# A change to a kernel

A Trainium2 kernel in raw Bass. Each change is traced through the code before it is run; then its result is given, and at the end why.

## The inputs

From the reference program:

~~~python
D_MODEL = 1024
BATCH = 1
SEQ = 512
DEPTH = 2
GRID_W = 64
CTX_LEN = 256
EPS = 1e-6
CONV_DIM = 512
CONV_WIDTH = 31
MLSTM_HEADS = 4
MLSTM_QK = 64
MLSTM_V = 128
MLSTM_CHUNK = 64
AB_SIZES = (CONV_DIM, CONV_DIM, MLSTM_HEADS * MLSTM_QK, MLSTM_HEADS * MLSTM_QK,
            MLSTM_HEADS * MLSTM_V, MLSTM_HEADS * MLSTM_V, 4 * MLSTM_HEADS)
AB_IN = sum(AB_SIZES)
AB_OUT = CONV_DIM + MLSTM_HEADS * MLSTM_V
MLA_HEADS = 16
MLA_Q_LORA = 512
MLA_KV_LORA = 256
MLA_NOPE = 64
MLA_ROPE = 32
MLA_V = 64
MLA_QK = MLA_NOPE + MLA_ROPE
MLA_IN = MLA_Q_LORA + MLA_KV_LORA + MLA_ROPE
ROPE_BASE = 10000.0
ATTN_BLOCK = 128
FFN_DIM = 2816
FFN_CONV_WIDTH = 3
DA_HEADS = 4
DA_HEAD_DIM = 64
DA_V_DIM = 2 * DA_HEAD_DIM
DA_QK = 2 * DA_HEADS * DA_HEAD_DIM
DA_WIDTH = DA_HEADS * DA_V_DIM
DIL_GROUPS = ((128, 1), (512, 4), (2048, 16))
DB_HEADS = 8
DB_HEAD_DIM = 64
DB_WIDTH = DB_HEADS * DB_HEAD_DIM
N_BRANCH = 2
FFN_HIDDEN = -(-8 * D_MODEL // (3 * 256)) * 256
Q_BLOCK = 128
def setup_inputs(seed=0):
    out = dict(first_inputs(seed))
    for name, value in second_inputs(seed + 1).items():
        if name != "x":
            out[name + "_2"] = value
    return out
def setup_inputs(seed=0):
    import zlib
    import numpy as np
    out = dict(_drawn_inputs(seed))
    spreads = {}
    factors = {'ab_ln_b': 4.162,
     'mla_q_norm': 8.0,
     'mla_q_gain': 8.0,
     'mla_k_gain': 8.0,
     'ffn_conv_b': 4.343}
    for name, (base, spread) in spreads.items():
        noise = np.random.default_rng([zlib.crc32(name.encode()), seed]).standard_normal(out[name].shape)
        drawn = base * np.exp(spread * noise) if base else spread * noise
        out[name] = jnp.asarray(drawn.astype(out[name].dtype))
    for name, factor in factors.items():
        out[name] = (out[name] * factor).astype(out[name].dtype)
    return out
~~~

## The kernel

This version passes the check below. Parts that the changes do not touch are left out, as marked.

~~~python
from contextlib import ExitStack
import concourse.bass as bass
import numpy as np
from concourse import mybir
F32 = mybir.dt.float32
F32R = mybir.dt.float32r
ACT = mybir.ActivationFunctionType
ALU = mybir.AluOpType
AX_X = mybir.AxisListType.X
P = 128
D = 1024
KD = D // P
T, C = 512, 256
TC = T + C
SLOTS = 3
LN_EXP = "natural_log_exp_and_others"
EPS = 1e-6
SUBLN_EPS = 1e-5
NEG = -1e30
HEADS_M, QK_M, V_M = 4, 64, 128
TAPS = 31
CT = 4
# ... lines 23 to 26 left out
LAYERS = 2
# ... lines 28 to 56 left out
G_GLU = [_take(2 * CT), _take(2 * CT)]
G_QKVO = [_take(13), _take(13)]
G_ABOUT = [_take(KD), _take(KD)]
# ... lines 60 to 72 left out
ADA_M = 6 * KD
ADA_G = 16
ADA_FIRST = KD
_cols = {}
# ... lines 77 to 82 left out
    _cols[_name] = _nc
    _nc += _n
N_PCOL = _nc
CM = {n: i * P for i, n in enumerate(("ident", "ones", "upto", "from", "mask_f", "mask_b", "flip"))}
N_CM = len(CM) * P
NORMS = ["mix_lat", "mix_ctx", "ln_lat", "ln_ctx", "ffn_lat", "ffn_ctx", "mla_lat", "mla_ctx", "cq", "ckv_lat", "ckv_ctx", "mla_ffn"]
NORMS += [f"{w}{l}" for l in range(LAYERS) for w in ("mixpre", "mixpost", "ffnpre", "ffnpost")]
_k = {"ln_lat": CT, "ln_ctx": CT, "cq": 4, "ckv_ctx": 2, "ckv_lat": 2}
N_KT = [_k.get(n, KD) for n in NORMS]
N_BASE = [sum(N_KT[:i]) for i in range(len(NORMS))]
N_OUT = [sum(k for k, n in zip(N_KT[:i], NORMS) if "post" not in n) for i in range(len(NORMS))]
ARENA = 13300
def program(nc, stream, ada, xT, cT, cond, lam, pcol, cmat, trope, brope, bmask, out):
    with ExitStack() as ctx:
        def sb(name, shape, dt=F32):
            return ctx.enter_context(nc.sbuf_tensor(name, shape, dt))
        def sem(name):
            return ctx.enter_context(nc.semaphore(name))
        x = sb("x", [P, KD, T])
        xc = sb("xc", [P, KD, C])
        with nc.sbuf_tensor("under", [P, 4, KD * T], F32) as under:
# ... lines 104 to 108 left out
        pc = sb("pc", [P, N_PCOL])
        cm = sb("cm", [P, N_CM])
        mod = sb("mod", [P, LAYERS * ADA_M, 2])
        attA, attP, attT = sb("attA", [P, 2, TC]), sb("attP", [P, 2, TC]), sb("attT", [P, 2, TC])
        hsum = sb("hsum", [P, 6, P])
        small = sb("small", [P, 512])
# ... lines 115 to 118 left out
        with nc.sbuf_tensor("arena", [P, ARENA], F32) as arena:
# ... lines 120 to 123 left out
        pB = ctx.enter_context(nc.psum_tensor("pB", [P, 1024], F32))
        pB2 = ctx.enter_context(nc.psum_tensor("pB2", [P, 512], F32))
        bank = [pB[:, 0:512], pB[:, 512:1024], pB2[:, :]]
        pS = ctx.enter_context(nc.psum_tensor("pS", [P, 1024], F32))
        pT = ctx.enter_context(nc.psum_tensor("pT", [P, 1024], F32))
        pO = ctx.enter_context(nc.psum_tensor("pO", [P, 512], F32))
# ... lines 130 to 138 left out
        def flat(t):
            return t[:, :, :].rearrange("p a b -> p (a b)")
# ... lines 141 to 145 left out
        def col(name, i=0, parts=slice(0, P)):
            return pc[parts, _cols[name] + i:_cols[name] + i + 1]
# ... lines 148 to 153 left out
        def dyn(j, n, base=0):
            return bass.ds(v(j * n + base), n)
        ident, ones = cm[:, CM["ident"]:CM["ident"] + P], cm[:, CM["ones"]:CM["ones"] + P]
# ... lines 157 to 162 left out
        lo_ready = sem("lo_ready")
        chunk_done = sem("chunk_done")
# ... lines 165 to 171 left out
        sq_ready, sq_used, rt_ready, rstd_ready = sem("sq_ready"), sem("sq_used"), sem("rt_ready"), sem("rstd_ready")
        nt_ready, nhi_ready, nlo_ready = sem("nt_ready"), sem("nhi_ready"), sem("nlo_ready")
        mean_sum, centred = sem("mean_sum"), sem("centred")
# ... lines 175 to 185 left out
        vm_turned, vm_copied = sem("vm_turned"), sem("vm_copied")
# ... lines 187 to 211 left out
        def wt(s, kt, c0=0, c1=P):
# ... lines 213 to 215 left out
        def rows(hi, lo, width, kt, c0, c1, base=0):
# ... lines 217 to 237 left out
        def act_hi_part(act, g):
            if not (isinstance(g, Lin) and g.a) and v(g) >= G_ALL:
                return
            s = g % SLOTS
            act.wait_ge(raw_full[s], v((g // SLOTS + 1) * 16))
            act.wait_ge(chunk_done, v(g + 1))
            act.activation(w_hi[:, s, :], w_raw[:, s, :], ACT.Copy).then_inc(hi_ready, 1)
        def done(g):
            return v(g + (1 + SLOTS))
        def ev(g):
            return evac[g % SLOTS], v(g // SLOTS + 2)
# ... lines 249 to 251 left out
        def act_square(act, name, kt, src, n, ready=None):
            c = NORMS.index(name)
            base = N_BASE[c]
# ... lines 255 to 259 left out
        def act_strip_square(act, name, kt, src, n, ready):
            base = N_BASE[NORMS.index(name)]
# ... lines 262 to 269 left out
        def act_root(act, name, n, eps=EPS):
            c = NORMS.index(name)
            kts, base = N_KT[c], N_BASE[c]
# ... lines 273 to 334 left out
        def pe_strip_sums(pe, name, k0, k1, n):
            c = NORMS.index(name)
            pe.wait_ge(rt_ready, c)
            pe.wait_ge(sq_ready, N_BASE[c] + k1)
# ... lines 339 to 341 left out
            last.then_inc(sq_used, k1 - k0)
        def pe_strip_end(pe, name, n):
            pe.wait_ge(part_ready, STRIPS.index(name) + 1)
            pe.matmul(pS[:, 0:n], ones, rt[:, 0:n], start=True, stop=False)
            pe.wait_ge(sq_ready, N_BASE[NORMS.index(name)] + KD)
            pe.matmul(pS[:, 0:n], ones, sq_strip[3][:, 0:n], start=False, stop=True).then_inc(sq_used, 1)
        def normed(name):
            return lambda kt: (nlo_ready, N_OUT[NORMS.index(name)] + kt + 1)
        def norm_done(name):
            c = NORMS.index(name)
            return N_OUT[c] + N_KT[c]
        n_ada = LAYERS * ADA_M // ADA_G * KD
# ... lines 354 to 361 stand in the diff
            return spare[(k - ADA_FIRST) % SLOTS]
        def pe_ada(pe, k):
            g, kt = k // KD, k % KD
            if k < ADA_FIRST:
                pe.wait_ge(ada_first[k], 16)
            else:
                pe.wait_ge(ada_in[(k - ADA_FIRST) % SLOTS], ((k - ADA_FIRST) // SLOTS + 1) * 16)
            if kt == 0 and ADA_BANK_FREE[g]:
                pe.wait_ge(ada_turned, ADA_BANK_FREE[g])
            for e in range(4):
                last = pe.matmul(ada_bank[g][32 * e:32 * e + 32, :], cond_pad[:, kt, :],
                                 ada_place(k)[:, e * 512:e * 512 + 512], start=(kt == 0), stop=(kt == KD - 1))
            last.then_inc(ada_used, 1)
        def dve_mod(dve, link, g):
            m0, m1 = g * ADA_G, (g + 1) * ADA_G
            dve.wait_ge(ada_used, (g + 1) * KD)
            dve.transpose(turned, ada_bank[g]).then_inc(ada_turned, 1)
            dve.wait_ge(ada_turned, g + 1)
            last = dve.tensor_tensor(mod[:, m0:m1, :], turned.rearrange("p (a b) -> p a b", b=32)[:, :, 0:2],
                                     pc[:, _cols["ada_b"] + m0:_cols["ada_b"] + m1].unsqueeze(2).broadcast_to([P, m1 - m0, 2]),
                                     ALU.add)
            link(dve, last)
            for l in range(LAYERS):
                for part in (1, 4):
                    o = l * ADA_M + part * KD
                    if m0 <= o < m1:
                        mp = mod[:, o:o + KD, :]
                        link(dve, dve.tensor_scalar(mp, mp, 1.0, None, ALU.add))
            dve.sem_inc(mod_ready, 1)
        PADW = (TAPS - 1) // 2
        up = [view(0, CT, T + 2 * PADW), view(2168, CT, C + 2 * PADW)]
# ... lines 393 to 398 left out
        grow = flat(attT)[0:40, 0:TC]
        prefix = [flat(attA)[0:56, 1024 + i * 192:1216 + i * 192] for i in range(2)]
        carry, carry_col = flat(attA)[0:1, 1408:1464], flat(attA)[0:56, 1464:1465]
        gt, ga = small[:, 128:224], small[:, 224:320]
        bcum, u_ = small[:, 320:368], small[:, 368:416]
# ... lines 404 to 410 stand in the diff
            return vm[:, t, h * (V_M + 1):(h + 1) * (V_M + 1)]
        gpad, cbuf, vbuf = view(8400, 3, T + 2), view(9942, 3, T), view(11478, 3, T)
        gpad_c = flat(attT)[:, 0:3 * (C + 2)].rearrange("p (a b) -> p a b", b=C + 2)
        cbuf_c = flat(attA)[:, 0:3 * C].rearrange("p (a b) -> p a b", b=C)
        vbuf_c = flat(attP)[:, 0:3 * C].rearrange("p (a b) -> p a b", b=C)
# ... lines 416 to 435 left out
        def pe_out(pe, g0, src, width, n, kts=KD, ready=None):
            if ready is not None:
                pe_first_chunks(pe, g0, 1, ready, src, width, n, kts)
            first = 0 if ready is None else 1
# ... lines 440 to 453 left out
        def act_out_squares(act, g0, made, name, src, n):
            act.preload_act_table_set(LN_EXP)
            for m in range(KD):
                if made + m < KD + 2:
                    act_hi_part(act, g0 + made + m)
                if m == KD - 1:
                    act_strip_part(act, name, n)
                act_strip_square(act, name, m, src, n, ev(g0 + m))
# ... lines 462 to 487 left out
        def pe_joint_ffn(pe):
# ... lines 489 to 503 left out
            for p, (j0, nj) in enumerate(PIECES):
                g0 = g_piece(0, p)
                first = 0 if p else 2
# ... lines 507 to 596 left out
        def pe_ffn(pe, call, norm, n, width, post=None, sums=None):
            sums = sums or post
            for p, (j0, nj) in enumerate(PIECES):
                g0 = g_piece(call, p)
                first = 0 if p else 2
# ... lines 602 to 715 left out
        def place(d, t):
            return ORDER[d].index(t)
        def gcol(d, t, h):
            return d * 24 + place(d, t) * 4 + h
        def pe_gates(pe, i):
# ... lines 721 to 726 stand in the diff
                        o = d * 512 + p * 8
                        last = pe.matmul(pS[:, o:o + 8], grow[r, t * P:(t + 1) * P], ident[r, r], start=True, stop=True)
# ... lines 729 to 738 left out
            elif i == 5:
                pe.wait_ge(u_ready, 1)
                pe.matmul(pS[0:24, 0:P], u_[:, 0:24], ident, start=True, stop=True)
                pe.matmul(pS[32:56, 0:P], u_[:, 24:48], const("flip"), start=True, stop=True).then_inc(u_rows, 1)
            elif i == 7:
                pe.wait_ge(prefix_max, 7)
                pe.matmul(pS[0:1, 512:568], prefix[1][:, 191:192], ident[0:56, 0:56], start=True, stop=True).then_inc(tile_max, 1)
# ... lines 746 to 748 left out
            elif i == 10:
                pe.wait_ge(cmax_rows, 1)
                pe.matmul(pS[:, 512:536], prefix[0][0:24, 64:192], ident[0:24, 0:24], start=True, stop=True)
                pe.matmul(pS[:, 32:56], prefix[0][32:56, 64:192], ident[32:56, 32:56], start=True, stop=True).then_inc(cmax_turned, 1)
            elif i == 11:
                pe.wait_ge(cmax_back, 1)
                pe.matmul(pS[:, 0:24], const("flip"), cm_back, start=True, stop=True).then_inc(cmax_flipped, 1)
# ... lines 756 to 759 left out
        def act_gates(act):
# ... lines 761 to 764 left out
            act.activation(ga, ga, ACT.Exp, scale=-1.0).then_inc(act_step, 1)
            act.wait_ge(act_step, 2)
            act.activation(ga, ga, ACT.Ln, bias=1.0).then_inc(gates_log, 1)
        def dve_gates(dve, link):
            dve.wait_ge(gates_sum, 1)
            dve.tensor_copy(gt[:, 0:48], pS[:, 0:48])
            dve.tensor_copy(gt[:, 48:96], pS[:, 512:560]).then_inc(gates_in, 1)
            for b in range(2):
# ... lines 773 to 784 stand in the diff
            for n in range(7):
# ... lines 786 to 791 stand in the diff
            for p in range(1, 6):
                for d in range(2):
                    o = d * 32 + p * 4
                    last = dve.tensor_tensor(c3[:, o:o + 4], c3[:, o - 4:o], m3[:, o - 4:o], ALU.max)
                link(dve, last)
            dve.sem_inc(carried, 1)
# ... lines 798 to 943 stand in the diff
            o = slice(kt * width, kt * width + NTOK[s])
            dve.tensor_tensor(dst[1][:, o], u_at(s)(kt), dst[0][:, o].bitcast(F32), ALU.subtract).then_inc(nlo_ready, 1)
        SCANS = 2 * HEADS_M
        STEPS = 6 * SCANS
# ... lines 948 to 953 left out
        ml_n, ml_nb, ml_nd, ml_s, ml_e, ml_p, ml_pv, ml_ev = (sem("ml_n"), sem("ml_nb"), sem("ml_nd"), sem("ml_s"), sem("ml_e"),
                                                              sem("ml_p"), sem("ml_pv"), sem("ml_ev"))
# ... lines 956 to 963 left out
        ITEMS.append(("F", HEADS_M - 1))
        def half_of(what, n):
            return slot2[ITEMS.index((what, n)) % 2]
# ... lines 967 to 974 stand in the diff
                pe.wait_ge(ml_p, n + 1)
            elif what == "N":
# ... lines 977 to 979 left out
        def pe_item(pe, item):
# ... lines 981 to 989 left out
            elif what == "S":
                q, kt = divmod(n, 6)
                d, h = q % 2, q // 2
                k0 = (h % 2) * 64
# ... lines 994 to 1005 left out
            return [(kt, t) for kt in range(6) for r0, r1 in queries(d, kt) for t in range(r0, r1) if place(d, t) // 3 == b][-1]
        def pe_values_step(pe, m):
# ... lines 1008 to 1018 stand in the diff
                    p = place(d, t)
                    last = pe.matmul(acc[:, p // 3, p % 3, :], expo[m % 3][:, t * P:(t + 1) * P], v_at(kt, h),
# ... lines 1021 to 1055 stand in the diff
                    pe_item(pe, ITEMS[at])
# ... lines 1057 to 1062 stand in the diff
            pe.wait_ge(ml_ev, SCANS)
            for e in range(2):
                pe_wait_chunk(pe, g + e)
            for kt in range(KD):
                if kt == CT:
                    pe_item(pe, ("F", HEADS_M - 1))
                if kt < CT:
                    pe.wait_ge(nlo_ready, N_OUT[NORMS.index("ln_lat")] + kt + 1)
# ... lines 1071 to 1101 left out
        def act_head_sums(act, h):
            act.wait_ge(ml_ev, 2 * h + 2)
# ... lines 1104 to 1108 left out
            act.activation(ss, ss, ACT.Ln, bias=EPS, scale=1.0 / V_M).then_inc(act_step, 1)
            act.wait_ge(act_step, 4 + 2 * h)
            act.activation(rss, ss, ACT.Exp, scale=-0.5).then_inc(hs_sq, 1)
        def act_head_high(act, h):
            act.wait_ge(hs_val, h + 1)
            o = CT + h
# ... lines 1115 to 1134 stand in the diff
                if kt == 2 and q % 2 == 0 and q:
                    act_head_sums(act, q // 2 - 1)
                if kt == 4 and q % 2 == 0 and q:
# ... lines 1138 to 1152 stand in the diff
                count[0] += 1
                ins.then_inc(s, 1)
                eng.wait_ge(s, count[0])
            return link
        def dve_bias_diag(dve, q):
            dve.wait_ge(ml_nb, q + 1)
            dve.tensor_tensor(ndiag[q % 2].rearrange("p (a b) -> p a b", b=P), nbig[q % 2].rearrange("p (a b) -> p a b", b=P),
                              const("mask_b" if q % 2 == 0 else "mask_f").unsqueeze(1).broadcast_to([P, 6, P]), ALU.add).then_inc(ml_nd, 1)
# ... lines 1161 to 1166 left out
                last = dve.scalar_tensor_tensor(pk, half_of("S", m)[:, a * P:b * P], QK_M ** -0.5, pk, ALU.mult, ALU.mult)
            last.then_inc(ml_p, 1)
        def dve_scan_end(dve, link, q):
# ... lines 1170 to 1179 left out
            if d == 0:
                if h >= 2:
                    dve.wait_ge(hs_lo, 2 * (h - 1))
                dve.tensor_tensor(hflat[h % 2].rearrange("p (b t e) -> p b t e", b=2, e=P), acc[:, :, :, 0:V_M],
                                  r3.unsqueeze(3).broadcast_to([P, 2, 3, P]), ALU.mult).then_inc(ml_ev, 1)
            else:
                dve.wait_ge(ml_ev, q)
                for p, t in enumerate(ORDER[1]):
                    last = dve.scalar_tensor_tensor(hs[:, t, :], acc[:, p // 3, p % 3, 0:V_M], rden6[:, p:p + 1], hs[:, t, :], ALU.mult, ALU.add)
                last.then_inc(ml_ev, 1)
        def dve_head_scale(dve, h):
            hs = hflat[h % 2].rearrange("p (a b) -> p a b", b=P)
            dve.wait_ge(hs_sq, h + 1)
            dve.tensor_tensor(hs, hs, rss.unsqueeze(2).broadcast_to([P, 6, P]), ALU.mult).then_inc(hs_scaled, 1)
# ... lines 1194 to 1197 left out
        def dve_head_low(dve, h):
            o = CT + h
            dve.wait_ge(hs_hi, 2 * h + 1)
            dve.tensor_tensor(h_lo[:, o * T:o * T + T], hflat[h % 2][:, C:TC], h_hi[:, o * T:o * T + T].bitcast(F32), ALU.subtract).then_inc(hs_lo, 1)
# ... lines 1202 to 1216 stand in the diff
                even = q % 2 == 0 and q
# ... lines 1218 to 1224 stand in the diff
                    dve_scan_end(dve, link, q - 1)
                if kt == 2 and even:
                    dve_head_scale(dve, h)
                if kt == 4 and q + 1 < SCANS:
# ... lines 1229 to 1234 stand in the diff
            dve_head_scale(dve, HEADS_M - 1)
            for kt in range(2, CT):
# ... lines 1237 to 1242 stand in the diff
        def pe_glu(pe, s, first=0):
            items(pe, 2 * CT - first, SLOTS, lambda m: pe_chunk(pe, m + G_GLU[s], *SRC[s], NTOK[s]), first)
        def pe_glu_first(pe):
            for e in range(2):
                pe_wait_chunk(pe, G_GLU[0] + e)
# ... lines 1248 to 1254 left out
                        last.then_inc(chunk_done, 1)
            pe_strip_sums(pe, "mix_ctx", 4, KD - 1, C)
# ... lines 1257 to 1262 stand in the diff
                pe_chunk(pe, G_QKVO[s] + i, src, width, NTOK[s])
# ... lines 1264 to 1277 stand in the diff
        def act_glu_first(act):
            g = G_GLU[0]
# ... lines 1280 to 1298 left out
        def act_glu(act, s, first=0):
            n = NTOK[s]
            for j in range(first, CT):
                g = G_GLU[s] + 2 * j
                act_hi_part(act, g + 2)
                act.wait_ge(chunk_done, done(g))
                if s * CT + j >= 3:
                    gp = g - 6 if j >= 3 else G_GLU[0] + 2 * (CT + j - 3)
                    act.wait_ge(*ev(gp + 1))
                act.activation(sig_g[(s * CT + j) % 3][:, 0:n], bank[g % SLOTS][:, 0:n], ACT.Sigmoid).then_inc(evac[g % SLOTS], 1)
                act_hi_part(act, g + 3)
        def dve_glu(dve, s, first=0, last=CT):
            n = NTOK[s]
# ... lines 1312 to 1318 stand in the diff
                                  ).then_inc(evac[(g + 1) % SLOTS], 1)
        def act_qkvo(act, s):
            n, c0 = NTOK[s], SEQ0[s]
            for i in range(13):
                g = G_QKVO[s] + i
                act_hi_part(act, g + 2)
                act.wait_ge(chunk_done, done(g))
                b = bank[g % SLOTS][:, 0:n]
                if i == 0:
                    act.activation(grow[:, c0:c0 + n], b[0:40, :], ACT.Identity, bias=col("gate_row", 0, slice(0, 40))).then_inc(evac[g % SLOTS], 1)
                elif i < 5:
                    act.activation((qm if i < 3 else km)[:, (i - 1) % 2, c0:c0 + n], b, ACT.Copy).then_inc(evac[g % SLOTS], 1)
                elif i < 9:
                    if s * HEADS_M + i >= 7:
                        act.wait_ge(vm_turned, s * HEADS_M + i - 6)
                    act.activation(vfeat[(i - 5) % 2][:, 0:n], b, ACT.Copy).then_inc(evac[g % SLOTS], 1)
                else:
                    act.activation(sig_o[:, i - 9, c0:c0 + n], b, ACT.Sigmoid).then_inc(evac[g % SLOTS], 1)
                if 5 < i <= 9:
# ... lines 1338 to 1346 stand in the diff
        th_high = [th[0][:, 3:6, :], flat(xc)[:, 0:3 * T].rearrange("p (a b) -> p a b", b=T)]
        o_row = view(3584, T)
        qraw = [view(4096, T), under[:, 0, 7 * T:8 * T]]
        kraw = [view(4608, TC), hsum[:, :, :].rearrange("p a b -> p (a b)")]
# ... lines 1351 to 1898 left out
        def kind(k):
            u = TURN_OF[k]
            first, n = turn_chunks(u)
# ... lines 1902 to 1958 left out
        def pe_scores(pe, l, u, t):
            n, par = (l * TURNS + u) * TB + t, u % 2
            first, cnt = turn_chunks(u)
# ... lines 1962 to 1999 left out
        def pe_weighted(pe, l, u, t):
            n, par = (l * TURNS + u) * TB + t, u % 2
            first, cnt = turn_chunks(u)
# ... lines 2003 to 2098 left out
        def act_exps(act, l, u, t):
            n = (l * TURNS + u) * TB + t
            act.wait_ge(pair_m, n + 1)
            for c in range(2):
                o = n % 2 * 2 + c
                src, scale = (pS[:, each(c)], 64 ** -0.5) if diff(u) else (flat(attA)[:, each(c)], 1.0)
# ... lines 2105 to 2479 left out
        def _(act):
            act.wait_ge(consts_in, 80)
            act.wait_ge(cond_zero, 1)
            act.activation(cond_pad[:, :, 0:2], cond_sb[:, :].rearrange("p (a b) -> p a b", b=2), ACT.Silu).then_inc(silu_done, 1)
            act_hi_part(act, 0)
            act_hi_part(act, 1)
            xt, xct = tile_of(x), tile_of(xc, C)
            act_norm(act, "mix_lat", xt, T, T)
            act_glu_first(act)
            act_glu(act, 0, 2)
            act_glu(act, 1)
# ... lines 2491 to 2497 stand in the diff
                act_high(act, "ffn_lat", m, T, T, lambda kt: modc(0, 3, kt, 0), (*H, 0))
                if m == KD - 1:
                    act_strip_part(act, "ffn_ctx", C)
                act_strip_square(act, "ffn_ctx", m, xct, C, ev(G_ABOUT[1] + m))
# ... lines 2502 to 2536 left out
        def _(dve):
# ... lines 2538 to 2556 left out
            xt, xct = tile_of(x), tile_of(xc, C)
# ... lines 2558 to 2563 left out
            dve_norm(dve, "mix_lat", xt, T, T, mods(0, 1, 0), mods(0, 0, 0), (*H, 0))
            dve_glu(dve, 0, 0, 1)
# ... lines 2566 to 2576 stand in the diff
            for m in range(KD + 1):
                dve_norm_tile(dve, "ffn_lat", m, xt, T, T, mods(0, 4, 0), mods(0, 3, 0), (*H, 0))
                if m < KD:
                    dve_residual(dve, G_ABOUT[1], m, xc, C, 0, 2, 1)
# ... lines 2581 to 2630 left out
def weight_stream(a):
# ... lines 2632 to 2650 left out
    for h0 in range(0, HEADS_A, 4):
        queries = []
        for h in (h0, h0 + 2):
            pair = np.zeros((P, KD, P), uq.dtype)
# ... lines 2655 to 2760 left out
~~~

## The check

Each version is built for the chip and then run in the instruction-level simulator with its race detector on. The run must end, and the outputs must be finite and agree with the reference within bounds. A version can fail by a data race, a semaphore race, a deadlock, NaN or inf, wrong values, a read of memory that it has not written, or a refusal by the build. The simulator fills memory that was never written with NaN and refuses most reads of bytes that still belong to an earlier tile.

## Change 1, to the kernel above

~~~diff
--- before.py
+++ after.py
@@ -354,8 +354,8 @@
         half = KD * T // 2
         spare = [under[:, 1, 0:half], under[:, 2, half:], under[:, 3, half:]]
         turned = under[:, 0, 0:512]
-        ada_bank = [bank[0], pO[:, :], pO[:, :], bank[2], pO[:, :], bank[2]]
-        ADA_BANK_FREE = (0, 0, 2, 0, 3, 4)
+        ada_bank = [bank[0]] + [bank[2]] * 5
+        ADA_BANK_FREE = (0, 0, 2, 3, 4, 5)
         def ada_place(k):
             if k < ADA_FIRST:
                 return view(k * half, half) if k < 6 else spare[k - 5]
@@ -404,7 +404,6 @@
         ncm, guard = small[:, 416:464], small[:, 464:512]
         cmx, cm_back, bplus = small[:, 128:176], small[:, 176:200], small[:, 224:272]
         den6, rden6, ss, rss = small[:, 44:50], small[:, 50:56], small[:, 56:62], small[:, 62:68]
-        stack = small[:, 68:100]
         SEQ0 = {0: C, 1: 0}
         WIDTH = (T, C)
         def v_at(t, h):
@@ -721,6 +720,7 @@
             if i == 1:
                 pe.wait_ge(*ev(G_QKVO[0]))
                 pe.wait_ge(*ev(G_QKVO[1]))
+                pe.wait_ge(tap_done[0], CT * TAPS)
                 for d in range(2):
                     r = slice(32 * d, 32 * d + 8)
                     for p, t in enumerate(ORDER[d]):
@@ -773,12 +773,15 @@
                 last = dve.memset(prefix[b], -3e38)
             last = dve.memset(carry, -3e38)
             link(dve, last)
+            dve_taps(dve, 1, TAPS_AHEAD, TAPS_AHEAD + 1)
             dve.wait_ge(gates_log, 1)
             dve.scalar_tensor_tensor(ga, gt, 0.0, ga, ALU.min, ALU.subtract).then_inc(logf_ready, 1)
+            dve_ln_centre(dve, 0)
             dve.wait_ge(prefix_sum, 1)
             link(dve, dve.tensor_copy(bcum, pS[:, 512:560]))
             dve.tensor_tensor(u_.rearrange("p (a h) -> p a h", h=4), gt.rearrange("p (a e) -> p a e", e=8)[:, :, 0:4],
                               bcum.rearrange("p (a h) -> p a h", h=4), ALU.subtract).then_inc(u_ready, 1)
+            dve_taps(dve, 1, TAPS_AHEAD + 1, TAPS_AHEAD + 4)
             dve.wait_ge(u_rows, 1)
             dve.tensor_copy(prefix[0][0:24, 64:192], pS[0:24, 0:P])
             link(dve, dve.tensor_copy(prefix[0][32:56, 64:192], pS[32:56, 0:P]))
@@ -786,6 +789,7 @@
                 a, b, s = prefix[n % 2], prefix[1 - n % 2], 1 << n
                 dve.tensor_tensor(b[:, 64:192], a[:, 64:192], a[:, 64 - s:192 - s], ALU.max).then_inc(prefix_max, 1)
                 dve.wait_ge(prefix_max, n + 1)
+            dve_taps(dve, 1, TAPS_AHEAD + 4, TAPS_AHEAD + 6)
             dve.wait_ge(tile_max, 1)
             c3 = carry[:, 0:56]
             m3 = pS[0:1, 512:568]
@@ -798,146 +802,94 @@
             dve.wait_ge(carry_turned, 1)
             link(dve, dve.tensor_copy(carry_col, pS[0:56, 0:1]))
             dve.tensor_scalar(prefix[0][:, 64:192], prefix[1][:, 64:192], carry_col, None, ALU.max).then_inc(cmax_rows, 1)
+            dve_ln_scale(dve, 0)
             dve.wait_ge(cmax_turned, 1)
             dve.tensor_copy(cm_back, pS[:, 32:56]).then_inc(cmax_back, 1)
             dve.tensor_copy(cmx[:, 0:24], pS[:, 512:536])
-            dve_taps(dve, 0, 30, TAPS)
+            dve_taps(dve, 1, TAPS_AHEAD + 6, TAPS_AHEAD + 8)
             dve.wait_ge(cmax_flipped, 1)
             link(dve, dve.tensor_copy(cmx[:, 24:48], pS[:, 0:24]))
             dve.tensor_scalar(ncm, cmx, -1.0, None, ALU.mult).then_inc(ncm_ready, 1)
             dve.tensor_tensor(bplus, bcum, cmx, ALU.add).then_inc(bplus_ready, 1)
         NTOK = (T, C)
-        CONVS = [(0, 2), (0, 3)] + [(1, j) for j in range(CT)]
-        diag = [under[:, j // 2, 2048 + j % 2 * TAPS * 32:2048 + (j % 2 + 1) * TAPS * 32] for j in range(CT)]
-        cbank = [pS[:, 0:512], pS[:, 512:1024], pT[:, 0:512], pT[:, 512:1024]]
-        cpart = [[flat(attP)[:, i * 512:i * 512 + 512] for i in range(3)] + [flat(attT)[:, 0:512]],
-                 [flat(attT)[:, i * 512:i * 512 + 512] for i in (1, 2)] + [flat(attA)[:, i * 512:i * 512 + 512] for i in range(2)]]
-        cacc = [flat(attT)[:, TC:TC + T], flat(hsum)[:, 0:T]]
         TAP_ORDER = list(range(1, TAPS)) + [0]
-        tap_done = sem("tap_done")
-        sq_ln = [under[:, 3, i * 512:i * 512 + 512] for i in range(2)]
-        rt_ln, rstd_ln = under[:, 3, 1024:1536], under[:, 3, 1536:2048]
-        conv_done, conv_ca, conv_cd, conv_sum, conv_out = (sem("conv_done"), sem("conv_ca"), sem("conv_cd"), sem("conv_sum"),
-                                                           sem("conv_out"))
-        diag_ready, stack_ready, ln_silu = sem("diag_ready"), sem("stack_ready"), sem("ln_silu")
+        TAPS_AHEAD = 8
+        tap_done = [sem("tap_done_lat"), sem("tap_done_ctx")]
+        tap_acc = [[pS[:, 0:T], pS[:, T:2 * T]], [pO[:, 0:C], pO[:, C:2 * C]]]
         def u_at(s):
             return lambda kt: up[s][:, kt, 0:NTOK[s]]
-        def dve_taps(dve, pair, a, b):
+        def dve_taps(dve, s, a, b):
+            w = NTOK[s]
             for n in range(a, b):
-                k = TAP_ORDER[n]
+                pair, m = divmod(n, TAPS)
+                k = TAP_ORDER[m]
                 for e in range(2):
-                    j, i = 2 * pair + e, 2 * (pair * TAPS + n) + e
+                    j, i = 2 * pair + e, 2 * n + e
                     if i >= 2:
-                        dve.wait_ge(tap_done, i - 1)
-                    uj, w = up[0][:, j, :], col("conv_w", j * TAPS + k)
-                    if n == 0:
-                        ins = dve.tensor_scalar(cacc[e], uj[:, k:k + T], w, col("conv_b", j), ALU.mult, ALU.add)
+                        dve.wait_ge(tap_done[s], i - 1)
+                    if m == 0:
+                        dve.wait_ge(*ev(G_GLU[s] + 2 * j + 1))
+                    uj, weight, acc_ = up[s][:, j, :], col("conv_w", j * TAPS + k), tap_acc[s][e]
+                    if m == 0:
+                        ins = dve.tensor_scalar(acc_, uj[:, k:k + w], weight, col("conv_b", j), ALU.mult, ALU.add)
                     else:
-                        ins = dve.scalar_tensor_tensor(cacc[e] if k else uj[:, 0:T], uj[:, k:k + T], w, cacc[e], ALU.mult, ALU.add)
-                    ins.then_inc(tap_done, 1)
-        def dve_stack(dve):
-            dve.tensor_reduce(stack, ident.rearrange("p (r m) -> p m r", m=32), AX_X, ALU.add).then_inc(stack_ready, 1)
-            dve.wait_ge(stack_ready, 1)
-        def dve_diag(dve):
-            dve.wait_ge(chunk_done, done(G_QKVO[0] + 12))
-            for j in range(CT):
-                w = pc[:, _cols["conv_w"] + j * TAPS:_cols["conv_w"] + (j + 1) * TAPS]
-                dve.tensor_tensor(diag[j].rearrange("p (k m) -> p k m", m=32), stack.unsqueeze(1).broadcast_to([P, TAPS, 32]),
-                                  w.unsqueeze(2).broadcast_to([P, TAPS, 32]), ALU.mult).then_inc(diag_ready, 1)
-        def pe_conv(pe, x):
-            s, j = CONVS[x]
-            n = NTOK[s]
-            pe.wait_ge(conv_ca, x)
-            pe.wait_ge(conv_cd, x)
-            pe.wait_ge(diag_ready, j + 1)
-            for k0 in range(0, TAPS, 4):
-                for c in range(min(4, TAPS - k0)):
-                    k = k0 + c
-                    for r in range(4):
-                        b = slice(32 * r, 32 * r + 32)
-                        last = pe.matmul(cbank[r][32 * c:32 * c + 32, 0:n], diag[j][b, 32 * k:32 * k + 32], up[s][b, j, k:k + n],
-                                         start=(k0 == 0), stop=(k + 4 >= TAPS))
-            last.then_inc(conv_done, 1)
-        def pe_conv_sum(pe, x):
-            s, j = CONVS[x]
-            n = NTOK[s]
-            pe.wait_ge(conv_ca, x + 1)
-            pe.wait_ge(conv_cd, x + 1)
-            if x >= 2:
-                pe.wait_ge(conv_out, x - 1)
-            for r in range(4):
-                last = pe.matmul(pB[32 * r:32 * r + 32, x % 2 * 512:x % 2 * 512 + n], stack, cpart[x % 2][r][:, 0:n], start=True, stop=True)
-            last.then_inc(conv_sum, 1)
-        def act_conv(act, x):
-            n = NTOK[CONVS[x][0]]
-            act.wait_ge(conv_done, x + 1)
-            if x >= 2:
-                act.wait_ge(conv_sum, x - 1)
-            for r in range(2):
-                last = act.activation(cpart[x % 2][r][:, 0:n], cbank[r][:, 0:n], ACT.Copy)
-            last.then_inc(conv_ca, 1)
-        def act_conv_out(act, x):
-            s, j = CONVS[x]
-            act.wait_ge(conv_sum, x + 1)
-            act.activation(u_at(s)(j), pB[:, x % 2 * 512:x % 2 * 512 + NTOK[s]], ACT.Identity, bias=col("conv_b", j)).then_inc(conv_out, 1)
-        def dve_conv(dve, x):
-            n = NTOK[CONVS[x][0]]
-            dve.wait_ge(conv_done, x + 1)
-            if x >= 2:
-                dve.wait_ge(conv_sum, x - 1)
-            for r in range(2, 4):
-                last = dve.tensor_copy(cpart[x % 2][r][:, 0:n], cbank[r][:, 0:n])
-            last.then_inc(conv_cd, 1)
+                        ins = dve.scalar_tensor_tensor(acc_ if k else uj[:, 0:w], uj[:, k:k + w], weight, acc_, ALU.mult, ALU.add)
+                    ins.then_inc(tap_done[s], 1)
         LN = ("ln_lat", "ln_ctx")
+        ln_bank = [pT[:, T:2 * T], pO[:, 0:C]]
+        ln_tmp = [[under[:, 0, 2048 + i * T:2048 + (i + 1) * T] for i in range(CT)],
+                  [under[:, 3, i * C:(i + 1) * C] for i in range(CT)]]
+        ln_rstd = [ln_bank[0], ln_tmp[1][1]]
+        ln_affine, ln_gate, ln_silu = sem("ln_affine"), sem("ln_gate"), sem("ln_silu")
         def pe_ln_mean(pe, s):
-            n = NTOK[s]
+            pe.wait_ge(tap_done[s], CT * TAPS)
             if s == 0:
-                pe.wait_ge(tap_done, 2 * TAPS)
-                pe.wait_ge(conv_out, CT - 2)
-            else:
-                pe.wait_ge(conv_out, len(CONVS))
+                pe.wait_ge(vm_copied, HEADS_M)
             pe.wait_ge(rt_ready, NORMS.index(LN[s]))
             for kt in range(CT):
-                last = pe.matmul(bank[2][:, 0:n], ones, u_at(s)(kt), start=(kt == 0), stop=(kt == CT - 1))
+                last = pe.matmul(ln_bank[s], ones, u_at(s)(kt), start=(kt == 0), stop=(kt == CT - 1))
             last.then_inc(mean_sum, 1)
         def pe_ln_squares(pe, s):
-            n, base = NTOK[s], N_BASE[NORMS.index(LN[s])]
+            base = N_BASE[NORMS.index(LN[s])]
             pe.wait_ge(centred, (s + 1) * CT)
             for kt in range(CT):
                 pe.wait_ge(sq_ready, base + kt + 1)
-                pe.matmul(bank[2][:, 0:n], ones, sq_ln[kt % 2][:, 0:n], start=(kt == 0), stop=(kt == CT - 1)).then_inc(sq_used, 1)
+                pe.matmul(ln_bank[s], ones, ln_tmp[s][kt], start=(kt == 0), stop=(kt == CT - 1)).then_inc(sq_used, 1)
+        def act_ln_squares(act, s, k0, k1):
+            for kt in range(k0, k1):
+                act.wait_ge(centred, s * CT + kt + 1)
+                act.activation(ln_tmp[s][kt], u_at(s)(kt), ACT.Square).then_inc(sq_ready, 1)
         def act_ln_root(act, s):
-            n = NTOK[s]
             c = NORMS.index(LN[s])
             base = N_BASE[c]
-            act.preload_act_table_set(LN_EXP)
-            for kt in range(CT):
-                act.wait_ge(centred, s * CT + kt + 1)
-                act.wait_ge(sq_used, base + kt - 1)
-                act.activation(sq_ln[kt % 2][:, 0:n], u_at(s)(kt), ACT.Square).then_inc(sq_ready, 1)
             act.wait_ge(sq_used, base + CT)
             act.wait_ge(nt_ready, base)
-            act.activation(rt_ln[:, 0:n], bank[2][:, 0:n], ACT.Ln, bias=EPS, scale=1.0 / (CT * P)).then_inc(rt_ready, 1)
+            act.activation(ln_tmp[s][0], ln_bank[s], ACT.Ln, bias=EPS, scale=1.0 / (CT * P)).then_inc(rt_ready, 1)
             act.wait_ge(rt_ready, c + 1)
-            act.activation(rstd_ln[:, 0:n], rt_ln[:, 0:n], ACT.Exp, scale=-0.5).then_inc(rstd_ready, 1)
-        def act_ln_silu(act, s):
-            base = N_BASE[NORMS.index(LN[s])]
-            for kt in range(CT):
-                act.wait_ge(nt_ready, base + kt + 1)
-                act.activation(u_at(s)(kt), u_at(s)(kt), ACT.Silu, scale=col("ln_g", kt), bias=col("ln_b", kt)).then_inc(ln_silu, 1)
+            act.activation(ln_rstd[s], ln_tmp[s][0], ACT.Exp, scale=-0.5).then_inc(rstd_ready, 1)
+        def act_ln_gate(act, s, k0, k1):
+            for kt in range(k0, k1):
+                act.wait_ge(ln_affine, CT * (s + 1) if s else kt + 1)
+                act.activation(ln_tmp[s][kt], u_at(s)(kt), ACT.Sigmoid).then_inc(ln_gate, 1)
         def act_ln_high(act, s, kt, dst, width):
             act.wait_ge(ln_silu, s * CT + kt + 1)
             act.activation(dst[0][:, kt * width:kt * width + NTOK[s]], u_at(s)(kt), ACT.Copy).then_inc(nhi_ready, 1)
         def dve_ln_centre(dve, s):
-            n = NTOK[s]
             dve.wait_ge(mean_sum, s + 1)
             for kt in range(CT):
-                dve.scalar_tensor_tensor(u_at(s)(kt), bank[2][:, 0:n], -1.0 / (CT * P), u_at(s)(kt), ALU.mult, ALU.add).then_inc(centred, 1)
+                dve.scalar_tensor_tensor(u_at(s)(kt), ln_bank[s], -1.0 / (CT * P), u_at(s)(kt), ALU.mult, ALU.add).then_inc(centred, 1)
         def dve_ln_scale(dve, s):
-            n = NTOK[s]
-            dve.wait_ge(rstd_ready, NORMS.index(LN[s]) + 1)
+            c = NORMS.index(LN[s])
+            dve.wait_ge(rstd_ready, c + 1)
             for kt in range(CT):
-                dve.tensor_tensor(u_at(s)(kt), u_at(s)(kt), rstd_ln[:, 0:n], ALU.mult).then_inc(nt_ready, 1)
+                dve.scalar_tensor_tensor(u_at(s)(kt), u_at(s)(kt), col("ln_g", kt), ln_rstd[s], ALU.mult, ALU.mult).then_inc(nt_ready, 1)
+            for kt in range(CT):
+                dve.wait_ge(nt_ready, N_BASE[c] + kt + 1)
+                dve.tensor_scalar(u_at(s)(kt), u_at(s)(kt), col("ln_b", kt), None, ALU.add).then_inc(ln_affine, 1)
+        def dve_ln_silu(dve, s):
+            for kt in range(CT):
+                dve.wait_ge(ln_gate, s * CT + kt + 1)
+                dve.tensor_tensor(u_at(s)(kt), u_at(s)(kt), ln_tmp[s][kt], ALU.mult).then_inc(ln_silu, 1)
         def dve_ln_low(dve, s, kt, dst, width):
             c = NORMS.index(LN[s])
             dve.wait_ge(nhi_ready, N_OUT[c] + kt + 1)
@@ -967,8 +919,8 @@
         def pe_slot_free(pe, item):
             i = ITEMS.index(item) - 2
             if i < 0:
-                pe.wait_ge(conv_ca, len(CONVS))
-                pe.wait_ge(conv_cd, len(CONVS))
+                pe.wait_ge(vm_copied, 2 * HEADS_M)
+                pe.wait_ge(nt_ready, N_BASE[NORMS.index("ln_lat")] + CT)
                 return
             what, n = ITEMS[i]
             if what == "S":
@@ -1008,11 +960,8 @@
             q, kt = divmod(m, 6)
             d, h = q % 2, q // 2
             pe.wait_ge(ml_p, m + 1)
-            if kt == 0:
-                if q:
-                    pe.wait_ge(ml_ev, q)
-                else:
-                    pe.wait_ge(conv_out, len(CONVS))
+            if kt == 0 and q:
+                pe.wait_ge(ml_ev, q)
             began = set() if kt == 0 else {0, 1}
             for a, b in queries(d, kt):
                 for t in range(a, b):
@@ -1021,35 +970,19 @@
                                      start=(p // 3 not in began), stop=((kt, t) == last_into(d, p // 3)))
                     began.add(p // 3)
             last.then_inc(ml_pv, 1)
-        def ada_in_conv(x):
-            k = ADA_FIRST + 2 * (x if x < 4 else x - 1)
-            return [k, k + 1] if x != 4 else []
         def ada_in_scan(m):
-            first = ADA_FIRST + 2 * (len(CONVS) - 1)
-            return [k for k in range(first, n_ada) if (k - first) * STEPS // (n_ada - first) == m]
+            return [k for k in range(ADA_FIRST, n_ada) if (k - ADA_FIRST) * (STEPS - 4) // (n_ada - ADA_FIRST) == m]
+        def taps_in_scan(m):
+            n, last = TAPS_AHEAD + 8, STEPS - 10
+            span = CT // 2 * TAPS - n
+            return n + span * min(m, last) // last, n + span * min(m + 1, last) // last
         def pe_mlstm(pe):
             pe.wait_ge(padded, 1)
             pe.wait_ge(ncm_ready, 1)
             for i in range(10, 13):
                 pe.wait_ge(*ev(G_QKVO[1] + i))
-            pe.wait_ge(vm_copied, 2 * HEADS_M)
-            pe.wait_ge(tap_done, 2 * TAPS)
-            for x in range(len(CONVS)):
-                pe_conv(pe, x)
-                if x:
-                    pe_conv_sum(pe, x - 1)
-                for k in ada_in_conv(x):
-                    pe_ada(pe, k)
-                if x == 3:
-                    pe_ln_mean(pe, 0)
-                if x == 5:
-                    pe_ln_squares(pe, 0)
-            pe_conv_sum(pe, len(CONVS) - 1)
             pe_item(pe, ("N", 0))
-            pe_ln_mean(pe, 1)
             pe_item(pe, ("S", 0))
-            pe_ln_squares(pe, 1)
-            pe.wait_ge(rt_ready, NORMS.index("ln_ctx") + 1)
             at = ITEMS.index(("S", 0)) + 1
             for m in range(STEPS):
                 while m + 1 < STEPS and at <= ITEMS.index(("S", m + 1)):
@@ -1057,6 +990,10 @@
                     at += 1
                 for k in ada_in_scan(m):
                     pe_ada(pe, k)
+                if m == STEPS - 8:
+                    pe_ln_mean(pe, 1)
+                if m == STEPS - 5:
+                    pe_ln_squares(pe, 1)
                 pe_values_step(pe, m)
         def pe_about(pe):
             g = G_ABOUT[0]
@@ -1115,20 +1052,11 @@
             act.activation(h_hi[:, o * T:o * T + T], hflat[h % 2][:, C:TC], ACT.Copy).then_inc(hs_hi, 1)
             act.activation(b_hi[:, o * C:o * C + C], hflat[h % 2][:, 0:C], ACT.Copy).then_inc(hs_hi, 1)
         def act_mlstm(act):
-            for x in range(len(CONVS)):
-                act_conv(act, x)
-                if x:
-                    act_conv_out(act, x - 1)
-                if x == 4:
-                    act_ln_root(act, 0)
-            act_conv_out(act, len(CONVS) - 1)
+            act.preload_act_table_set(LN_EXP)
             act.wait_ge(bplus_ready, 1)
             act.activation(guard, bplus, ACT.Exp, scale=-1.0).then_inc(guard_ready, 1)
             act_bias_rows(act, 0)
-            act_ln_root(act, 1)
-            act_ln_silu(act, 0)
-            act_ln_silu(act, 1)
-            act.preload_act_table_set(LN_EXP)
+            act_hi_part(act, G_ABOUT[0] + 2)
             for m in range(STEPS):
                 q, kt = divmod(m, 6)
                 act_weights(act, m)
@@ -1138,15 +1066,20 @@
                     act_head_high(act, q // 2 - 1)
                 if kt == 5 and q + 1 < SCANS:
                     act_bias_rows(act, q + 1)
+                if m == STEPS - 7:
+                    act_ln_squares(act, 1, 0, CT)
+                if m == STEPS - 4:
+                    act_ln_root(act, 1)
             act.wait_ge(ml_pv, STEPS)
             act.wait_ge(mod_ready, n_ada // KD)
             for kt in range(CT):
                 act_ln_high(act, 0, kt, H, T)
             act_head_sums(act, HEADS_M - 1)
             act.wait_ge(hs_lo, 2 * HEADS_M - 2)
+            act_head_high(act, HEADS_M - 1)
+            act_ln_gate(act, 1, 0, CT)
             for kt in range(CT):
                 act_ln_high(act, 1, kt, B, C)
-            act_head_high(act, HEADS_M - 1)
         def link_on(s):
             count = [0]
             def link(eng, ins):
@@ -1202,15 +1135,7 @@
             dve.wait_ge(hs_hi, 2 * h + 2)
             dve.tensor_tensor(b_lo[:, o * C:o * C + C], hflat[h % 2][:, 0:C], b_hi[:, o * C:o * C + C].bitcast(F32), ALU.subtract).then_inc(hs_lo, 1)
         def dve_mlstm(dve, link):
-            for x in range(len(CONVS)):
-                dve_conv(dve, x)
-                if x == 4:
-                    dve_ln_centre(dve, 0)
-                    dve_mod(dve, link, 1)
-            dve_ln_scale(dve, 0)
             dve_bias_diag(dve, 0)
-            dve_ln_centre(dve, 1)
-            dve_ln_scale(dve, 1)
             for m in range(STEPS):
                 q, kt = divmod(m, 6)
                 h = q // 2 - 1
@@ -1218,7 +1143,7 @@
                 if kt == 3 and even:
                     dve_head_value(dve, h)
                 dve_weighted(dve, m)
-                for g in range(2, n_ada // KD):
+                for g in range(1, n_ada // KD):
                     if m and g * KD + KD - 1 in ada_in_scan(m - 1):
                         dve_mod(dve, link, g)
                 if kt == 0 and q:
@@ -1229,6 +1154,13 @@
                     dve_bias_diag(dve, q + 1)
                 if kt == 5 and even:
                     dve_head_low(dve, h)
+                if m == 2:
+                    dve_ln_silu(dve, 0)
+                dve_taps(dve, 1, *taps_in_scan(m))
+                if m == STEPS - 8:
+                    dve_ln_centre(dve, 1)
+                if m == STEPS - 4:
+                    dve_ln_scale(dve, 1)
             dve_scan_end(dve, link, SCANS - 1)
             for kt in range(2):
                 dve_ln_low(dve, 0, kt, H, T)
@@ -1237,6 +1169,7 @@
                 dve_ln_low(dve, 0, kt, H, T)
             dve_head_value(dve, HEADS_M - 1)
             dve_head_low(dve, HEADS_M - 1)
+            dve_ln_silu(dve, 1)
             for kt in range(CT):
                 dve_ln_low(dve, 1, kt, B, C)
         SRC = ((H, T), (B, C))
@@ -1257,6 +1190,8 @@
             pe_chunk(pe, G_GLU[0] + 2, H, T, T)
             pe_strip_end(pe, "mix_ctx", C)
             pe_glu(pe, 0, 3)
+        def vm_turn(k):
+            return k % 2 * 512 if k < HEADS_M else 0
         def pe_qkvo(pe, s):
             src, width = SRC[s]
             for i in range(13):
@@ -1264,14 +1199,20 @@
                 if 5 < i <= 9:
                     k = s * HEADS_M + i - 6
                     pe.wait_ge(*ev(G_QKVO[s] + i - 1))
-                    if k >= 2:
+                    if s:
+                        pe.wait_ge(vm_copied, k)
+                    elif k >= 2:
                         pe.wait_ge(vm_copied, k - 1)
                     for t in range(NTOK[s] // P):
-                        o = k % 2 * 512 + t * P
+                        o = vm_turn(k) + t * P
                         last = pe.transpose(pT[:, o:o + P], vfeat[k % 2][:, t * P:(t + 1) * P], ident)
                     last.then_inc(vm_turned, 1)
                 if s == 1:
                     pe_gates(pe, i)
+                    if i == 2:
+                        pe_ln_mean(pe, 0)
+                    if i == 6:
+                        pe_ln_squares(pe, 0)
         def act_sigmoid(act, g):
             act.wait_ge(chunk_done, done(g))
             act.activation(sig_g[g // 2 % 3][:, 0:T], bank[g % SLOTS][:, 0:T], ACT.Sigmoid).then_inc(evac[g % SLOTS], 1)
@@ -1312,7 +1253,9 @@
             for j in range(first, last):
                 g = G_GLU[s] + 2 * j
                 if s:
-                    dve_taps(dve, 0, j, j + 1)
+                    dve_taps(dve, 0, 11 + 3 * j, 14 + 3 * j)
+                elif j >= 2:
+                    dve_taps(dve, 0, (0, 5)[j - 2], (5, 11)[j - 2])
                 dve.wait_ge(*ev(g))
                 dve.wait_ge(chunk_done, done(g + 1))
                 dve.tensor_tensor(up[s][:, j, PADW:PADW + n], bank[(g + 1) % SLOTS][:, 0:n], sig_g[(s * CT + j) % 3][:, 0:n], ALU.mult
@@ -1338,9 +1281,15 @@
                     h, k = i - 6, s * HEADS_M + i - 6
                     act.wait_ge(vm_turned, k + 1)
                     act.activation(vm[:, c0 // P:(c0 + n) // P, h * (V_M + 1):h * (V_M + 1) + V_M],
-                                   pT[:, k % 2 * 512:k % 2 * 512 + n].rearrange("p (a b) -> p a b", b=P), ACT.Copy).then_inc(vm_copied, 1)
+                                   pT[:, vm_turn(k):vm_turn(k) + n].rearrange("p (a b) -> p a b", b=P), ACT.Copy).then_inc(vm_copied, 1)
                 if s == 1 and i == 2:
                     act_gates(act)
+                if s == 1 and i in (4, 5):
+                    act_ln_squares(act, 0, 2 * (i - 4), 2 * (i - 3))
+                if s == 1 and i == 7:
+                    act_ln_root(act, 0)
+                if s == 1 and i >= 10:
+                    act_ln_gate(act, 0, (0, 1, 2)[i - 10], (1, 2, 4)[i - 10])
         PAIRS_A, UNITS = HEADS_A // 2, HEADS_A * TB
         th = [view(0, 6, T), None]
         th_low = [th[0][:, 0:3, :], flat(attT)[:, 0:3 * T].rearrange("p (a b) -> p a b", b=T)]
@@ -2491,7 +2440,7 @@
             act_qkvo(act, 0)
             act_qkvo(act, 1)
             act_mlstm(act)
-            act_out_squares(act, G_ABOUT[0], 2, "ffn_lat", xt, T)
+            act_out_squares(act, G_ABOUT[0], SLOTS, "ffn_lat", xt, T)
             act_root(act, "ffn_lat", T)
             for m in range(KD):
                 act_hi_part(act, G_ABOUT[1] + 2 + m)
@@ -2566,11 +2515,8 @@
             dve_norm(dve, "mix_ctx", xct, C, C, mods(0, 1, 1), mods(0, 0, 1), (*B, 0))
             dve_glu(dve, 0, 1)
             dve_glu(dve, 1)
-            dve_stack(dve)
-            for i in range(13):
-                dve.wait_ge(lo_ready, G_QKVO[0] + i + SLOTS)
-                dve_taps(dve, 0, CT + 2 * i, CT + 2 * i + 2)
-            dve_diag(dve)
+            dve_taps(dve, 0, 23, CT // 2 * TAPS)
+            dve_taps(dve, 1, 0, TAPS_AHEAD)
             dve_gates(dve, link)
             dve_mlstm(dve, link)
             dve_out_residual(dve, G_ABOUT[0], x, T, 0, 2, 0)
~~~

### Trace

1. The hunks in order.
 - `ada_bank` groups 1..5 move to `bank[2]`; `ADA_BANK_FREE` becomes (0,0,2,3,4,5).
 - `stack` in `small` goes.
 - `pe_gates` i=1 gains a `tap_done[0]` wait.
 - `dve_gates` gains taps of s=1, `dve_ln_centre(0)` and `dve_ln_scale(0)`.
 - The PE convolution (`diag`, `cbank`, `cpart`, `conv_*`) is removed; all taps run on DVE, accumulating in `pS` (latent) and `pO` (context).
 - The layer norm uses `ln_bank` (`pT` upper bank, `pO`), `ln_tmp` in `under`, and Sigmoid plus a multiply in place of Silu.
 - `pe_slot_free`, `pe_values_step`, `pe_mlstm`, `act_mlstm` and `dve_mlstm` lose the conv waits and gain taps and norm steps.
 - `vm_turn` keeps s=1 transposes in `pT` bank 0.
 - `pe_qkvo` and `act_qkvo` gain the latent norm.
 - `dve_glu` and the main DVE body are re-timed; `act_out_squares` takes `SLOTS`.

2. Ada banks. `n_ada` = 2*96/2/16*8 = 48, so 40 chunks start at k=8. `(k-8)*44//40` gives k=8 at m=0, k=18 at 11, k=47 at 42: at most one per step. Does group 1 meet a busy `bank[2]`? `pe_mlstm` waits `ev(G_QKVO[1]+10..12)`, which covers the last user of each bank. Group 2 waits `ada_turned` 2, which group 1's transpose gives; group 5 waits 5. Group 4 ends at k=39, m=34; `dve_mod(4)` runs at DVE m=35 after `dve_weighted(35)`. PE waits at m=35, having already issued S(36), so DVE can get there. Group 5 ends at m=42 and its mod runs at m=43, under STEPS=48. ACT still waits `mod_ready` 6 before `act_ln_high`, so `turned` in `under[:,0,0:512]` is free by then.

3. Tap ranges. Latent: j=2 runs 0..5, j=3 5..11, then 11..23 over the four s=1 trips, then 23..62. Sum 62 trips, two increments each: 124 = `CT * TAPS`. Context: 0..8, 8..9, 9..12, 12..14, 14..16, then `taps_in_scan`: span 46, last 38; m=0 gives 16..17, m=37 gives 60..62, m>=38 gives 62..62. No gap and no repeat.

4. Tap hazards. Trip i waits `i - 1`, so i-2, the same accumulator, has finished. At n=31 (i=62) it waits 61, so the old sum in i=60 has been read before it is overwritten. Tap k=0 comes last and overwrites `uj[:, 0:w]` only after m=29's reads. `m == 0` waits `ev(G_GLU[s]+2j+1)`, the write of `up`. The pads of `up[1]` are now read by DVE, not by PE after `padded`; who fills them stands in omitted lines, so no fault can be charged to them. Operands: one PSUM input, fp32 PSUM output, which the Trainium skill's PSUM page permits.

5. Is `pS` busy when taps begin? Norm sums of `mix_ctx` use `pS`; DVE has run `dve_norm` for `mix_ctx`, which follows the root that reads `pS`, before `dve_glu(dve, 0, 1)`. The next PE write to `pS` printed is `pe_gates` i=1, which waits all 124 taps. `pO` is no longer an ada bank; PE first enters it in `pe_ln_mean(1)`, after `tap_done[1]` 124. Both accumulators there share a bank but only DVE touches it.

6. Latent norm during QKVO of s=1. PE i=2 waits `tap_done[0]`, `vm_copied` 4, `rt_ready` 2, then writes `pT[:, 512:1024]`. From k=4 on, `vm_turn` is 0, so turns are in bank 0, and `vm_copied >= k` keeps PE off ACT's read of that bank. DVE centres after `logf_ready`; ACT squares at i=4,5 wait `centred`; PE squares at i=6; ACT root at i=7; DVE scale after `cmax_rows`; ACT gate at i=10..12.
 Does this cycle? DVE's centre needs only PE i=2 and ACT's `act_gates` at i=2. PE i=5 waits `u_ready`, after the centre. PE chunk 6 needs the hi part from ACT i=4, issued before the squares. PE i=10 waits `cmax_rows`, which precedes `dve_ln_scale(0)`. ACT i=10 makes hi of chunk 12 before its gate. No loop.

7. `ln_tmp[0]` is `under[:,0,2048:4096]`. The removed `diag` began there once QKVO[0]'s last chunk was done; ACT at s=1 i=4 has waited for a later chunk. Root writes tmp[0] after `sq_used` 20, and Exp writes the PSUM bank after PE finished and DVE centred. Gate kt waits `ln_affine`, later than `rstd_ready`, so tmp[0] is not still needed. `dve_ln_silu(0)` reads at m=2; head 0's high part comes at m=16 and depends on a later DVE step.

8. First scan items. Removed, among others: `conv_ca`, `conv_cd`, `conv_out`, `vm_copied`. `pe_slot_free` now waits `vm_copied` 8 and `nt_ready` of `ln_lat` complete, closing reads of both `pT` banks and giving PE `vm`. `ncm_ready` closes `pS` (the copies into `cmx` precede it). The `conv_out` wait guarded `pB`, now covered by the evacuation waits.

9. Context norm in the scan. PE m=40 mean; DVE centre at m=40; ACT squares m=41; PE squares m=43; ACT root and DVE scale m=44. At m=40 (q=6, kt=4) DVE also calls `dve_bias_diag(7)`, needing ACT's `act_bias_rows` at m=41. Does ACT then hang on `centred`? `act_bias_rows` stands before `act_ln_squares`, so DVE is released first. PE's mean waits only on taps ended at m=37. At m=44 DVE has S(44), issued in PE m=43, and ACT has values 41. No cycle.
 `ln_rstd[1]` is `ln_tmp[1][1]`: its square was consumed (`sq_used`) before Exp, and the s=1 gate waits `ln_affine` 8, so every scale has read it.

10. Tail. ACT: high(0), sums, head high 3, gate(1), high(1). DVE: lows(0), head value, head low, silu(1), lows(1). Head low waits ACT's head high, gate waits m=44's affine, silu waits gate, high waits silu, low waits high. One direction. `ln_tmp[1]` is overwritten by no printed step before `ln_silu`.

11. Weight parts. `act_hi_part(G_ABOUT[0]+2)` waits for QKVO[1] chunk 12 and `raw_full`. Then made=3 covers g0+3..g0+9 for m=0..6, the old g0+2..g0+9 in all. Wait at m is chunk g0+m done, which the square at m needs anyway. The queue that fills the raw slot stands in omitted lines; if it sat behind ada refills in one queue, ACT would block before the scan, but nothing printed says so. The dropped `lo_ready` waits guarded no bytes that the taps touch.

12. Weighing. No printed line gives a fault. The riskiest new access is the DVE accumulation in `pS` next to the gate matmuls, closed by `pe.wait_ge(tap_done[0], CT * TAPS)`. Remaining doubt lies in the omitted pad fill and the raw stream. The forecast is a pass.

Verdict before the run: it passes the check (chance of passing: 77 in 100).

### Result

The version passed the check. It also gave the right result on a Trainium2 chip.

## Why change 1 passed

A near version failed with a data race:

~~~text
RaceCondition: Single-core race (core 0)
READ(arena) without proper synchronization with prior op WRITE(arena) which is DVE instruction #51, but this READ is only synchronized with DVE instructions through #48.
Prior Instruction I-22123 : DVE TensorTensor wait:S[chunk_done]>=7 out=[dt.float32@arena_set+557:[[13300, 128], [1, 512]]] in=[dt.float32@pB_set:[[1024, 128], [1, 512]], dt.float32@under_set+10752:[[16384, 128], [1, 512]]] op=AluOpType.mult  update:S[evac0]++1
[cut]
~~~

From that version to this one:

~~~diff
--- before.py
+++ after.py
@@ -828,4 +828,6 @@
                     if i >= 2:
                         dve.wait_ge(tap_done[s], i - 1)
+                    if m == 0:
+                        dve.wait_ge(*ev(G_GLU[s] + 2 * j + 1))
                     uj, weight, acc_ = up[s][:, j, :], col("conv_w", j * TAPS + k), tap_acc[s][e]
                     if m == 0:
~~~

The weak place is the early first tap. `dve_glu` now calls `dve_taps(dve, 0, (0, 5)[j - 2], (5, 11)[j - 2])` at the top of trip j=2, right after trip j=1 wrote `up[0]`. Writer and reader both run on DVE, and the Trainium skill's VectorE page says the DRAIN does not make a same-engine read-after-write safe. The line that orders them is `dve.wait_ge(*ev(G_GLU[s] + 2 * j + 1))` under `if m == 0:`.

The near version lacks just that line. Its message fits: offset 557 is 542 + 15, the data of `up[0]` tile 1; `chunk_done` 7 is `done(3)`; `evac0` is its increment. With `G_GLU[0]` at 0, which these values imply, the added wait is `evac0 >= 3`, on that write's own semaphore. The reading instruction is cut from the message; it is likely tap n=0, e=1. The rule comes from the message and the skill page.

In the old kernel n=0 ran in the s=1 pass, after the `dve.wait_ge(*ev(g))` of trips j=2 and j=3. Trip j=3 waits on `evac0` for chunk 6, which takes in chunk 3's increment.

The trace in hindsight. Step 4 decided it: it names the `m == 0` wait as covering the write of `up`, though in one clause, without saying that DVE order alone fails or that the call moved earlier. Step 12 ranks "DVE accumulation in `pS`" as riskiest; the near run points to the first read of `up`.

Step 9 is false in "waits only on taps ended at m=37": `pe_ln_mean` also waits `rt_ready` for 3, given by `act_ln_root(act, 0)`. The conclusion stands. Step 1 is false in "groups 1..5 move to `bank[2]`": groups 3 and 5 were there already, so only groups 1, 2 and 4 move. The other counts recompute: 48 ada chunks, 124 tap increments, `taps_in_scan` 60..62 at m=37.

Steps 4, 5, 8, 9 and 11 lean on left-out lines: pad fill, the `mix_ctx` root, where `acc` lies, `act_weights`, the raw stream. The pass settles the pad and raw-stream doubts for this version.

To carry over. When a change moves a VectorE read closer to the VectorE write that feeds it, find the semaphore wait that orders the two: a later wait that covered the pair by accident in the old order may now come after the read.
